# A change to a kernel

A Trainium2 kernel in Tile. Each change is traced through the code before it is run; then its result is given, and at the end why.

## The inputs

From the reference program:

~~~python
D_MODEL = 1024
BATCH = 1
SEQ = 1024
DEPTH = 1
DEC_BATCH = 1
DEC_SEQ = 1024
PAST_LEN = 128
N_MEM = 256
DA_HEADS = 4
DA_DH = D_MODEL // 16
DA_DV = 2 * DA_DH
DA_W = DA_HEADS * DA_DV
CV_W = D_MODEL // 4
CONV_K = 3
MX_HEADS = 4
MX_DH = D_MODEL // 16
MX_W = MX_HEADS * MX_DH
MIX_W = DA_W + CV_W + MX_W
QK_W = 2 * DA_HEADS * DA_DH
SPLITS = (QK_W, QK_W, DA_W, DA_W, CV_W, CV_W, CV_W, CV_W, MX_W, MX_W)
IN_W = sum(SPLITS)
ROPE_THETA = 500000.0
ROT_DIM = DA_DH // 4
Q_BLOCK = 128
ALPHA = (2 * DEPTH) ** 0.25
BETA = (8 * DEPTH) ** -0.25
LN_EPS = 1e-5
kernel_name = "hybrid_diffattn_shortconv_memxattn_encoder"
_first_inputs = setup_inputs
_narrow_inputs = setup_inputs
~~~

The reference program's inputs, by name, type and shape:

~~~text
x_prompt: float32 [1, 1024, 1024]
x_sample: float32 [1, 1024, 1024]
mem_prompt: float32 [1, 256, 1024]
mem_sample: float32 [1, 256, 1024]
in_ln_g: float32 [1024]
in_ln_b: float32 [1024]
w_in: float32 [1, 1024, 3584]
w_mem_kv: float32 [1, 1024, 512]
lam_q1: float32 [1, 64]
lam_k1: float32 [1, 64]
lam_q2: float32 [1, 64]
lam_k2: float32 [1, 64]
subln_g: float32 [1, 128]
conv_w: float32 [1, 3, 256]
w_o: float32 [1, 1024, 1024]
ln_g: float32 [1, 1024]
ln_b: float32 [1, 1024]
~~~

## The kernel

This version passes the check below. Parts that the changes do not touch are left out, as marked.

~~~python
import heapq
import math
from contextlib import ExitStack
import numpy as np
import concourse.bass as bass
import concourse.tile as tile
from concourse import mybir
from concourse.masks import make_identity
from concourse._compat import with_exitstack
F32 = mybir.dt.float32
F32R = mybir.dt.float32r
AF = mybir.ActivationFunctionType
ALU = mybir.AluOpType
AX = mybir.AxisListType
PSUM = bass.MemoryType.PSUM
DRAM = bass.MemoryType.DRAM
P = 128
D = 1024
S = 1024
HS = 512
KB = D // P
H = 4
DH = 64
NMEM = 256
ROT = 16
THETA = 500000.0
ALPHA = 2.0 ** 0.25
EPS = 1e-5
LAM_INIT = 0.8 - 0.6 * math.exp(0.0)
QSCALE = DH ** -0.5
Q0, K0, V0, G0 = 0, 512, 1024, 1536
CB, CC, CH, CG = 2048, 2304, 2560, 2816
QM, GM = 3072, 3328
MKV = 3584
X1, X2, X3 = 3000, 4200, 6200
PD = 1000
T0, T1 = 2500, 17000
N0, G1 = 14500, 2000
XL, Y1 = 24000, 3500
P2 = 2000
WS = 2500, 5000
# ... lines 42 to 77 stand in the diff
        self.t, self.n, self.due = 0.0, 0, []
    def pe(self, ns):
        self.t += ns
        while self.due and self.due[0][0] <= self.t:
            heapq.heappop(self.due)[2]()
    def after(self, ns, fn):
        done = []
        def once():
            if not done:
                done.append(True)
                fn()
        self.n += 1
        heapq.heappush(self.due, (self.t + ns, self.n, once))
        return once
# ... lines 92 to 96 left out
def encoder(ctx, tc, x0, x1, xt0, xt1, memt, wt, wo, cols, lam4, rope, ln_rows, y0, y1):
    nc = tc.nc
    X, XT, Y = (x0, x1), (xt0, xt1), (y0, y1)
    fl = Flow()
    after = fl.after
    ctx.enter_context(tc.manual_schedule())
    pool = ctx.enter_context(tc.tile_pool(name="sb", bufs=1))
# ... lines 104 to 115 stand in the diff
        G.tensor_scalar(out, x, scale, 1.0, op0=ALU.mult, op1=ALU.mult)
    def lo_of(out, x, hi, eng=None):
        (eng or V).tensor_tensor(out, x, hi.bitcast(F32), op=ALU.subtract)
    def flat(t, offset, ap):
        return bass.AP(tensor=t.tensor, offset=t.offset + offset, ap=ap)
    const = {}
    def constants():
        ident = const["ident"] = pool.tile([P, P], F32, name="ident")
        make_identity(nc, ident)
        ones = const["ones"] = pool.tile([P, 1], F32, name="ones")
        G.memset(ones, 1.0)
        mhalf = const["mhalf"] = pool.tile([P, 8], F32, name="mhalf")
# ... lines 128 to 135 stand in the diff
        V.tensor_scalar(gain, ccol[:, 22:23], 0.5 * (1.0 - LAM_INIT), None, op0=ALU.mult)
        cwh = const["cwh"] = pool.tile([P, 2, 3], F32, name="cwh")
        V.tensor_scalar(cwh, ccol[:, 16:22].rearrange("p (j k) -> p j k", j=2), 0.5, None, op0=ALU.mult)
        lpr = sb([P, 2, DH], F32, "sq", "lpr")
# ... lines 140 to 142 left out
        V.reduce_sum(ls, lpr, axis=AX.X)
        le = pool.tile([P, 2], F32, name="le")
        A.activation(le, ls, AF.Exp)
        lam = pool.tile([P, 1], F32, name="lam")
        V.tensor_scalar(lam, le[:, 0:1], le[:, 1:2], LAM_INIT, op0=ALU.subtract, op1=ALU.add)
        lamneg = const["lamneg"] = pool.tile([P, 1], F32, name="lamneg")
# ... lines 149 to 164 stand in the diff
                hT[n, k, half] = sb([P, HS], F32R, f"{n}{k}_{half}", f"hT{n}{k}_{half}")
    def row_stats(g, t, xt):
        st = stats[g]
        bs = sb([P, 2, 6], F32, "small", "bs")
        for j in range(2):
# ... lines 170 to 210 stand in the diff
        rows = sb([P, 2, HS], F32, tag, "strow")
        dma(rows, flat(st_d[g], half * HS, [[0, P], [S, 2], [1, HS]]))
        shifts = sb([P, 2, HS], F32, tag2, "shifts")
        c = slice(half * HS, half * HS + HS)
        def step(kb):
# ... lines 216 to 222 stand in the diff
            after(times[0], lambda: A.activation(shift, rows[:, 0], AF.Identity, bias=bk, scale=gk))
            after(times[0], lambda: V.scalar_tensor_tensor(x, x, gk, rows[:, 1], op0=ALU.mult, op1=ALU.mult))
            def close():
                if g:
                    G.tensor_tensor(x, x, shift, op=ALU.add)
                    hi_of(hi, x)
                else:
                    V.tensor_tensor(x, x, shift, op=ALU.add)
                    A.activation(hi, x, AF.Copy)
            after(times[1], close)
            after(times[2], lambda: lo_of(lo, x, hi))
        for kb in range(KB):
# ... lines 235 to 238 left out
            raws[key] = sb([P, D], F32, "wraw", "wraw")
# ... lines 240 to 242 left out
    def weights_split(key, eng=None, parts=1):
        if key not in split:
            weights_load(key)
            raw = raws.pop(key)
            wh = sb([P, D], F32R, "wh", "wh")
            wl = sb([P, D], F32R, "wl", "wl")
            halves = [slice(i * HS, (i + 1) * HS) for i in range(2)]
# ... lines 250 to 264 left out
    class Fillers:
# ... lines 266 to 279 left out
        def step(self):
# ... lines 281 to 294 left out
            if self.k == 0:
                keys = self.ahead(self.i)
                for old in [o for o in split if o not in keys[:2]]:
                    del split[old]
# ... lines 299 to 307 stand in the diff
            if name in ("MK", "MV"):
                hh, hl = memh[kb][:, 0], memh[kb][:, 1]
# ... lines 310 to 320 left out
            if self.k == KB:
                self.i += 1
                self.k = 0
                EVAC[name](ps, j, g, half)
            fl.pe(650)
            return True
# ... lines 327 to 365 stand in the diff
        A.activation(s, ps, AF.Copy)
        if half == 0:
# ... lines 368 to 374 stand in the diff
            A.activation(vt, pt, AF.Copy)
            after(1500, lambda: hi_of(vh, vt))
            after(3000, lambda: lo_of(vl, vt, vh))
            fl.pe(440)
        extra.append((fl.t + 3000, turn))
    def silu2(out, ps):
        th = sb([P, HS], F32, "ev", "tanh")
        A.activation(th, ps, AF.Tanh, scale=0.5)
        V.scalar_tensor_tensor(out, th, 1.0, ps, op0=ALU.add, op1=ALU.mult)
    def evac_gate(dst):
        def go(ps, j, g, half):
            s = sb([P, HS], F32, "ev", "gs")
            silu2(s, ps)
# ... lines 388 to 396 stand in the diff
        A.activation(s, ps, AF.Copy)
        cv["c", half] = s
    def evac_ch(ps, j, g, half):
# ... lines 400 to 414 left out
    def evac_cb(ps, j, g, half):
        y = cv["y"][:, half * HS:half * HS + HS]
        V.tensor_tensor(y, ps, y, op=ALU.mult)
    def evac_cg(ps, j, g, half):
        s2 = sb([P, HS], F32, "ev", "s2")
        silu2(s2, ps)
        y = cv["y"]
        def join():
            G.tensor_tensor(s2, s2, y[:, half * HS:half * HS + HS], op=ALU.mult)
            store(mix_d[g][half][4 + j], s2, 2000)
# ... lines 425 to 431 stand in the diff
        t, raw = memh[kb]
        A.activation(t[:, 0], raw, AF.Copy)
        lo_of(t[:, 1], raw, t[:, 0])
        memh[kb] = t
    def evac_mk(ps, j, g, half):
        s = sb([P, HS], F32, "ev", "mks")
        A.activation(s, ps, AF.Copy)
        store(km_d[j], s)
    def evac_mv(ps, j, g, half):
# ... lines 441 to 447 stand in the diff
            A.activation(o, pt, AF.Copy)
# ... lines 449 to 459 stand in the diff
            extra.remove(due)
            due[1]()
    class Job:
# ... lines 463 to 523 stand in the diff
                gt = sb([P, HS], F32, "gt", "gt")
# ... lines 525 to 626 stand in the diff
            A.activation(bot, po[DH:P, :], AF.Copy)
            if h % 2 == 0:
                self.og = sb([P, HS], F32, "og", "ogm")
            og = self.og
            V.tensor_tensor(og[r0:r0 + DH, :], po[0:DH, :], bot, op=ALU.add)
            if h % 2 == 1:
                gt = self.gt[p]
                V.scalar_tensor_tensor(og, og, 0.5, gt, op0=ALU.mult, op1=ALU.mult)
                store(mix_d[self.g][self.half][6 + p], og)
        def end_head(self):
            po = self.po
            self.sq = sb([P, HS], F32, "sq", "sq")
            A.activation(self.sq, po, AF.Square)
            self.og = sb([P, HS], F32, "og", "og")
# ... lines 641 to 647 stand in the diff
            V.scalar_tensor_tensor(ms, pr, 1.0 / P, r0, op0=ALU.mult, op1=ALU.mult)
            rs = sb([P, 4], F32, "small", "rs")
            G.tensor_tensor(ms, ms, r0, op=ALU.mult)
            G.tensor_scalar(ms, ms, 1.0, EPS, op0=ALU.mult, op1=ALU.add)
            G.tensor_tensor(ms, ms, const["mhalf"][:, 0:4], op=ALU.pow)
# ... lines 653 to 717 stand in the diff
        for n, step in enumerate(steps):
            for fn in step:
                fn()
            while done < total * (n + 1) // len(steps):
                fillers.step()
                done += 1
# ... lines 724 to 730 stand in the diff
            W[kb, n] = wh, wl
            def split():
                hi_of(wh, raw)
                after(1200, lambda: lo_of(wl, raw, wh))
            after(WS[n], split)
        for kb in range(KB):
# ... lines 737 to 744 left out
    class Out:
        def __init__(self, g, t):
            self.g, self.t = g, t
        def load(self):
# ... lines 749 to 758 stand in the diff
            self.late = after(1500, lambda: lo_of(self.ml, self.mr, self.mh))
# ... lines 760 to 766 stand in the diff
                after(2200 + 2000 * n, lambda c=c: G.tensor_tensor(xt[:, c], xt[:, c], ab[:, c], op=ALU.add))
        def passes(self, n, kb):
# ... lines 769 to 771 left out
            wh, wl = W[kb, n]
# ... lines 773 to 778 left out
                    self.bs = sb([P, 2, 6], F32, "small", "bso")
# ... lines 780 to 783 left out
        def finish(self):
            lg, lb = W["rows"][2:4]
            mv = sb([P, 2], F32, "small", "mvo")
            V.bn_aggr(mv, self.bs)
            ve = sb([P, 1], F32, "small", "veo")
            G.tensor_scalar(ve, mv[:, 1:2], 1.0, EPS, op0=ALU.mult, op1=ALU.add)
            G.tensor_tensor(ve, ve, const["mhalf"][:, 0:1], op=ALU.pow)
# ... lines 791 to 793 left out
            def scale(c):
# ... lines 795 to 798 left out
                else:
                    A.dma_start(dst, y[:, c])
            for n in range(2):
                c = slice(n * HS, n * HS + HS)
# ... lines 803 to 823 stand in the diff
        for g, names, halves in group:
            its += items(g, names, halves)
        until.append(len(its))
    outs = [Out(g, t) for g in range(2) for t in range(8)]
# ... lines 828 to 854 left out
    fillers = Fillers(its)
    early = []
    jobs = [Job(g, h, half) for g in range(2) for h in (0, 1, 2, 3, None) for half in range(2)]
# ... lines 858 to 861 left out
    for kb in range(1, KB):
# ... lines 863 to 872 left out
    for kb in range(KB):
# ... lines 874 to 878 left out
    for t in range(8):
        if t > 3:
            after(2500 + 1500 * (t - 4), lambda t=t: load_x(t))
        at = T0 + 1600 * t if t < 4 else T1 + 1600 * (t - 4)
# ... lines 883 to 889 stand in the diff
            xq.append(sb([P, 2, HS], F32, "e0", "xq"))
            dma(xq[k], xt0[2 * k * P:2 * (k + 1) * P, HS:S].rearrange("(k p) c -> p k c", p=P))
    after(XL, load_xt)
    after(T1 + 4 * 1600 + 4000, lambda: norm_rows(0, 1, G1, "e1", "cu", (Y1, Y1 + 1000, Y1 + 2500), xq))
    for kb in range(KB):
        early.append((N0 + 900 * kb, lambda kb=kb: norm_transpose(0, kb)))
    while fillers.i < n_first:
        fillers.step()
# ... lines 898 to 912 stand in the diff
        if n < 2:
            for i in range(4):
                after(1000 + 8000 * i, lambda t=4 * n + i: stats_step(t))
# ... lines 916 to 935 stand in the diff
def kernel(x_prompt, x_sample, mem_prompt, mem_sample, in_ln_g, in_ln_b, w_in, w_mem_kv,
           lam_q1, lam_k1, lam_q2, lam_k2, subln_g, conv_w, w_o, ln_g, ln_b):
    import concourse.bacc as bacc
    from concourse.bass_utils import run_bass_kernel_spmd
# ... lines 940 to 946 stand in the diff
    cols[:, 8:16] = a(in_ln_b).reshape(KB, P).T
    cols[:, 16:22] = a(conv_w)[0].reshape(3, 2, P).transpose(2, 1, 0).reshape(P, 6)
# ... lines 949 to 963 left out
~~~

## The check

Each version is built for the chip and then run in the instruction-level simulator with its race detector on. The run must end, and the outputs must be finite and agree with the reference within bounds. A version can fail by a data race, a semaphore race, a deadlock, NaN or inf, wrong values, a read of memory that it has not written, or a refusal by the build. The simulator fills memory that was never written with NaN and refuses most reads of bytes that still belong to an earlier tile. Tile gives a tile its slot at its first write; tiles of one tag take their slots in the order in which the code first writes them, while other ready work may be reordered; a deadlock over slots is found when the kernel is built.

## Change 1, to the kernel above

~~~diff
--- before.py
+++ after.py
@@ -42,36 +42,26 @@
 W0, W1 = 2500, 1500
 LAG = 2200
 FD = 800
+RD = 2500
 MD = 800
-SETS = (("A", 1), ("B", 1), ("N", 6), ("V", 4), ("G", 4), ("CB", 2), ("CC", 2), ("CH", 2), ("CG", 2),
+SETS = (("Q", 4), ("K", 4), ("V", 4), ("G", 4), ("CB", 2), ("CC", 2), ("CH", 2), ("CG", 2),
         ("QM", 2), ("GM", 2), ("MK", 2), ("MV", 2))
 TILE = {}
 for _n, _c in SETS:
     for _j in range(_c):
         TILE[_n, _j] = len(TILE)
 NT = len(TILE)
-def column_order():
-    hc = np.arange(8)[:, None] * DH
-    tiles = []
-    for off in (0, ROT // 2):
-        x = (hc + off + np.arange(ROT // 2)[None, :]).reshape(-1)
-        tiles.append(np.concatenate([Q0 + x, K0 + x]))
-    rest = (hc + ROT + np.arange(DH - ROT)[None, :]).reshape(-1)
-    tiles.extend(np.concatenate([Q0 + rest, K0 + rest]).reshape(6, P))
-    for base, n in ((V0, 4), (G0, 4), (CB, 2), (CC, 2), (CH, 2), (CG, 2), (QM, 2), (GM, 2), (MKV, 4)):
-        for j in range(n):
-            tiles.append(base + j * P + np.arange(P))
-    return np.concatenate(tiles)
+SWAP = list(range(8, 16)) + list(range(8)) + list(range(16, 32))
+MEMORDER = (0, 2, 1, 3)
 def rope_tables():
     inv = (np.float32(THETA) ** (-np.arange(0, ROT, 2, dtype=np.float32) / np.float32(ROT))).astype(np.float32)
     ang = np.arange(S, dtype=np.float32)[:, None] * inv[None, :]
-    out = np.zeros((2, P, 2, HS), np.float32)
-    for i, f in enumerate((np.cos, np.sin)):
-        t = f(ang).astype(np.float32).T
-        full = np.tile(t, (16, 1))
-        full[:64] *= np.float32(QSCALE)
-        out[0, :, i] = full[:, :HS]
-        out[1, :, i] = full[:, HS:]
+    cos, sin = np.cos(ang).astype(np.float32).T, np.sin(ang).astype(np.float32).T
+    out = np.zeros((P, 2, S), np.float32)
+    out[:, 0] = 1.0
+    for r in (0, DH):
+        out[r:r + 8, 0], out[r + 8:r + 16, 0] = cos, cos
+        out[r:r + 8, 1], out[r + 8:r + 16, 1] = -sin, sin
     return out
 class Flow:
     def __init__(self):
@@ -104,12 +94,13 @@
     dram = ctx.enter_context(tc.tile_pool(name="dr", bufs=1, space=DRAM))
     psS = ctx.enter_context(tc.tile_pool(name="psS", bufs=2, space=PSUM))
     psF = ctx.enter_context(tc.tile_pool(name="psF", bufs=1, space=PSUM))
-    psT = ctx.enter_context(tc.tile_pool(name="psT", bufs=1, space=PSUM))
+    psX = ctx.enter_context(tc.tile_pool(name="psX", bufs=1, space=PSUM))
     psO = ctx.enter_context(tc.tile_pool(name="psO", bufs=1, space=PSUM))
-    BUFS = dict(wraw=2, wh=2, wl=2, raw=2, kst=3, qraw=2, qd=3, vh=2, vl=2, e0=8, e1=1, tr=2, th=2, tl=2,
-                ev=4, gt=2, og=2, sq=1, rb=1, xt=2, r0=4, cu=1, cy=1, small=16)
+    BUFS = dict(wraw=2, wh=2, wl=2, kh=2, kl=2, qh=3, ql=3, vh=2, vl=2, e0=8, ev=5, gt=2, og=2, small=16)
     def sb(shape, dt, tag, name):
         return pool.tile(shape, dt, tag=tag, name=name, bufs=BUFS.get(tag, 1))
+    def bank(shape, name):
+        return psX.tile(shape, F32, tag="x", name=name)
     dma = nc.sync.dma_start
     V, G, A, T = nc.vector, nc.gpsimd, nc.scalar, nc.tensor
     def hi_of(out, x, scale=1.0):
@@ -128,8 +119,9 @@
         G.memset(mhalf, -0.5)
         ccol = const["ccol"] = pool.tile([P, 32], F32, name="ccol")
         dma(ccol, cols)
-        lamt = const["lamt"] = sb([P, 4, DH], F32, "rb", "lamt")
+        lamt = const["lamt"] = sb([P, 4, DH], F32, "gt", "lamt")
         dma(lamt, flat(lam4, 0, [[0, P], [DH, 4], [1, DH]]))
+        const["rope"] = pool.tile([P, 2, S], F32, name="ropet")
     def small_constants():
         ccol, lamt = const["ccol"], const["lamt"]
         gain = const["gain"] = pool.tile([P, 1], F32, name="gain")
@@ -149,16 +141,14 @@
         V.tensor_scalar(lamneg, lam, -1.0, None, op0=ALU.mult)
     def dt_(shape, name):
         return dram.tile(shape, F32, name=name)
-    qk_d = [dt_([16, DH, S], f"qk{g}") for g in range(2)]
     g_d = [dt_([H, P, S], f"gate{g}") for g in range(2)]
-    qm_d = [dt_([2, P, S], f"qm{g}") for g in range(2)]
     gm_d = [dt_([2, P, S], f"gm{g}") for g in range(2)]
     km_d = dt_([2, P, 2 * NMEM], "km")
     vm_d = dt_([4, P, NMEM], "vm")
     mix_d = [[dt_([KB, P, HS], f"mix{g}_{i}") for i in range(2)] for g in range(2)]
     st_d = [dt_([2, S], f"stat{g}") for g in range(2)]
-    stats = [pool.tile([P, 8, 2], F32, name=f"st{g}") for g in range(2)]
-    hT, W = {}, {("shift", g): pool.tile([P, 8], F32, name=f"shift{g}") for g in range(2)}
+    stats = [pool.tile([P, 2, 8], F32, name=f"st{g}") for g in range(2)]
+    hT, W = {}, {}
     def new_hT(half):
         for k in range(KB):
             for n in "hl":
@@ -170,41 +160,46 @@
             V.bn_stats(bs[:, j, :], xt[:, j * HS:(j + 1) * HS])
         mv = sb([P, 2], F32, "small", "mv")
         V.bn_aggr(mv, bs)
-        ve = sb([P, 1], F32, "small", "ve")
-        V.tensor_scalar(ve, mv[:, 1:2], EPS, None, op0=ALU.add)
-        V.tensor_scalar(st[:, t, 0:1], mv[:, 0:1], -1.0, None, op0=ALU.mult)
-        after(PD, lambda: G.tensor_tensor(st[:, t, 1:2], ve, const["mhalf"][:, 0:1], op=ALU.pow))
+        nm = sb([P, 2], F32, "small", "nm")
+        V.tensor_scalar(nm[:, 0:1], mv[:, 0:1], -1.0, None, op0=ALU.mult)
+        V.tensor_scalar(nm[:, 1:2], mv[:, 1:2], EPS, None, op0=ALU.add)
+        def finish():
+            G.tensor_tensor(st[:, 1, t:t + 1], nm[:, 1:2], const["mhalf"][:, 0:1], op=ALU.pow)
+            G.tensor_tensor(st[:, 0, t:t + 1], nm[:, 0:1], st[:, 1, t:t + 1], op=ALU.mult)
+        after(PD, finish)
     xs = []
     def load_x(t):
-        xs.append(sb([P, D], F32, ("kst", "kst", "kst", "qd", "qd", "qd", "cu", "cy")[t], "x"))
+        xs.append(sb([P, D], F32, ("kh", "kh", "kl", "kl", "vh", "vh", "vl", "vl")[t], "x"))
         dma(xs[t], X[0][t * P:(t + 1) * P, :])
     def norm_tile(t):
         st = stats[0]
-        V.tensor_scalar(xs[t], xs[t], st[:, t, 0:1], st[:, t, 1:2], op0=ALU.add, op1=ALU.mult)
+        A.activation(xs[t], xs[t], AF.Identity, bias=st[:, 0, t:t + 1], scale=st[:, 1, t:t + 1])
     def norm_transpose(half, kb):
         gcol, bcol = const["ccol"][:, 0:8], const["ccol"][:, 8:16]
         pt = psS.tile([P, S], F32, tag="s", name="pt")[:, 0:HS]
         for i in range(4):
             T.transpose(pt[:, i * P:(i + 1) * P], xs[4 * half + i][:, kb * P:(kb + 1) * P], const["ident"])
-        hf = sb([P, HS], F32, "xt", "hf")
+        hf = sb([P, HS], F32, "ev", "hf")
         A.activation(hf, pt, AF.Identity, bias=bcol[:, kb:kb + 1], scale=gcol[:, kb:kb + 1])
         hi_of(hT["h", kb, half], hf)
         lo_of(hT["l", kb, half], hf, hT["h", kb, half])
         fl.pe(440)
-    def keep_stats(g, t0, t1):
-        n, st, shift = t1 - t0, stats[g], W["shift", g]
-        G.tensor_tensor(shift, st[:, :, 0], st[:, :, 1], op=ALU.mult)
-        def keep():
-            for i, v in enumerate((shift[:, t0:t1], st[:, t0:t1, 1])):
-                dma(flat(st_d[g], i * S + t0 * P, [[1, P], [P, n]]), v)
-        after(1000, keep)
+    def keep_stats(g):
+        def turn():
+            pw = bank([16, P], "pst")
+            T.transpose(pw, stats[g].rearrange("p i t -> p (i t)"), const["ident"])
+            rw = sb([16, P], F32, "sq", "strw")
+            A.activation(rw, pw, AF.Copy)
+            fl.pe(110)
+            after(800, lambda: dma(st_d[g].rearrange("i (t c) -> (i t) c", c=P), rw))
+        extra.append((fl.t, turn))
     def stats_step(t):
         x = sb([P, D], F32, "cu" if t % 2 else "cy", "xs")
         dma(x, X[1][t * P:(t + 1) * P, :])
         def run():
             row_stats(1, t, x)
             if t == 7:
-                after(2000, lambda: keep_stats(1, 0, 8))
+                after(3000, lambda: keep_stats(1))
         after(5000, run)
     def norm_rows(g, half, gap, tag, tag2, times, xs=None):
         gcol, bcol = const["ccol"][:, 0:8], const["ccol"][:, 8:16]
@@ -216,7 +211,7 @@
             if xs:
                 x = xs[kb // 2][:, kb % 2]
             else:
-                x = sb([P, HS], F32, "xt", "xt")
+                x = sb([P, HS], F32, "ev", "xt")
                 dma(x, XT[g][kb * P:(kb + 1) * P, c])
             hi, lo = hT["h", kb, half], hT["l", kb, half]
             gk, bk, shift = gcol[:, kb:kb + 1], bcol[:, kb:kb + 1], shifts[:, kb % 2]
@@ -299,9 +294,6 @@
                 weights_split(key)
                 self.keys = keys
                 self.ps = self.next_bank(f"p{name}")
-                if name == "A":
-                    rot["cs"] = sb([P, 2, HS], F32, "raw", "cs")
-                    dma(rot["cs"], rope[half])
             wh, wl = split[key]
             kb, ps = self.k, self.ps
             k = slice(kb * P, (kb + 1) * P)
@@ -327,39 +319,32 @@
         def next_bank(self, name):
             self.bank ^= 1
             return psF.tile([P, HS], F32, tag=f"f{self.bank}", name=name)
-        def side_bank(self, shape, name):
-            return psF.tile(shape, F32, tag=f"f{self.bank ^ 1}", name=name)
         def left(self):
             return sum(KB for it in self.items[self.i:] if it[0] != "do") - self.k
     def store(dst, src, ns=1500):
         after(ns, lambda: dma(dst, src))
-    rot = {}
-    def evac_a(ps, j, g, half):
-        cs = rot["cs"]
-        t = [sb([P, HS], F32, "ev", f"rt{i}") for i in range(2)]
-        V.tensor_tensor(t[0], ps, cs[:, 0], op=ALU.mult)
-        V.tensor_tensor(t[1], ps, cs[:, 1], op=ALU.mult)
-        rot["a"] = cs, t
-    def evac_b(ps, j, g, half):
-        cs, t = rot["a"]
-        u = [sb([P, HS], F32, "ev", f"ru{i}") for i in range(2)]
-        V.tensor_tensor(u[0], ps, cs[:, 1], op=ALU.mult)
-        V.tensor_tensor(u[1], ps, cs[:, 0], op=ALU.mult)
+    QT, KT = {}, {}
+    def rotated(ps, half, scale, outs):
+        c, r = slice(half * HS, half * HS + HS), const["rope"]
+        sw = sb([P, HS], F32, "ev", "sw")
+        V.stream_shuffle(sw, ps, SWAP)
+        t = sb([P, HS], F32, "ev", "rt")
+        V.tensor_tensor(t, ps, r[:, 0, c], op=ALU.mult)
+        hi, lo = outs
         def join():
-            G.tensor_tensor(t[0], t[0], u[0], op=ALU.subtract)
-            G.tensor_tensor(t[1], u[1], t[1], op=ALU.add)
-            for i in range(2):
-                store(qk_d[g][:, 48 + 8 * i:56 + 8 * i, half * HS:half * HS + HS], t[i], 2500)
+            G.tensor_tensor(sw, sw, r[:, 1, c], op=ALU.mult)
+            G.tensor_tensor(t, t, sw, op=ALU.add)
+            after(RD, lambda: A.activation(hi, t, AF.Copy, scale=scale))
+            after(RD + 1000, lambda: V.scalar_tensor_tensor(
+                lo, t, scale, hi.bitcast(F32), op0=ALU.mult, op1=ALU.subtract))
         after(1500, join)
-    def evac_n(ps, j, g, half):
-        s = sb([P, HS], F32, "ev", "qks")
-        A.activation(s, ps, AF.Copy, scale=QSCALE if j < 3 else 1.0)
-        r, i = 0, j // 3
-        while r < P:
-            n, o = divmod((j % 3) * P + r, 48)
-            cnt = min(48 - o, P - r)
-            store(qk_d[g][8 * i + n, o:o + cnt, half * HS:half * HS + HS], s[r:r + cnt, :])
-            r += cnt
+    def evac_q(ps, j, g, half):
+        QT[g, j, half] = [sb([P, HS], F32R, tag, tag) for tag in ("qh", "ql")]
+        rotated(ps, half, QSCALE, QT[g, j, half])
+    def evac_k(ps, j, g, half):
+        if (g, j) not in KT:
+            KT[g, j] = [sb([P, S], F32R, tag, tag) for tag in ("kh", "kl")]
+        rotated(ps, half, 1.0, [t[:, half * HS:half * HS + HS] for t in KT[g, j]])
     vhl = {}
     def evac_v(ps, j, g, half):
         s = sb([P, HS], F32, "ev", "vs")
@@ -368,7 +353,7 @@
             vhl[g, j] = (sb([P, 8, P], F32R, "vh", "vh"), sb([P, 8, P], F32R, "vl", "vl"))
         vh, vl = (t[:, 4 * half:4 * half + 4, :] for t in vhl[g, j])
         def turn():
-            pt = fillers.side_bank([P, 4, P], "pvt")
+            pt = bank([P, 4, P], "pvt")
             for i in range(4):
                 T.transpose(pt[:, i, :], s[:, i * P:(i + 1) * P], const["ident"])
             vt = sb([P, 4, P], F32, "ev", "vt")
@@ -388,9 +373,17 @@
             store(dst[g][j, :, half * HS:half * HS + HS], s, 2500)
         return go
     def evac_qm(ps, j, g, half):
-        s = sb([P, HS], F32, "ev", "qms")
-        A.activation(s, ps, AF.Copy, scale=QSCALE)
-        store(qm_d[g][j, :, half * HS:half * HS + HS], s)
+        if j:
+            hi, lo = [sb([P, HS], F32R, tag, tag) for tag in ("qh", "ql")]
+        else:
+            if half == 0:
+                cv["qm"] = [sb([P, S], F32R, tag, tag) for tag in ("kh", "kl")]
+            hi, lo = [t[:, half * HS:half * HS + HS] for t in cv["qm"]]
+        QT[g, "m", j, half] = hi, lo
+        t = sb([P, HS], F32, "ev", "qms")
+        A.activation(t, ps, AF.Copy, scale=QSCALE)
+        after(1500, lambda: hi_of(hi, t))
+        after(3000, lambda: lo_of(lo, t, hi))
     cv = {}
     def evac_cc(ps, j, g, half):
         s = sb([P, HS], F32, "ev", "ccs")
@@ -425,7 +418,7 @@
         after(2000, join)
     memh = []
     def load_mem(kb):
-        raw = sb([P, HS], F32, ("th", "tl", "og", "gt")[kb % 4], "mraw")
+        raw = sb([P, HS], F32, ("th", "tl", "og", "cu")[kb % 4], "mraw")
         dma(raw, memt[kb])
         memh.append([sb([P, 2, HS], F32R, "e0", "memh"), raw])
     def split_mem(kb):
@@ -441,7 +434,7 @@
         s = sb([P, HS], F32, "ev", "mvs")
         A.activation(s, ps, AF.Copy)
         def turn():
-            pt = fillers.side_bank([P, 4, P], "pmt")
+            pt = bank([P, 4, P], "pmt")
             for i in range(4):
                 T.transpose(pt[:, i, :], s[:, i * P:(i + 1) * P], const["ident"])
             o = sb([P, 4, P], F32, "ev", "mvo")
@@ -449,11 +442,11 @@
             fl.pe(440)
             store(vm_d.rearrange("t p c -> p t c")[:, :, j * P:(j + 1) * P], o)
         extra.append((fl.t + 2000, turn))
-    EVAC = dict(A=evac_a, B=evac_b, N=evac_n, V=evac_v, G=evac_gate(g_d), CB=evac_cb, CC=evac_cc, CH=evac_ch,
+    EVAC = dict(Q=evac_q, K=evac_k, V=evac_v, G=evac_gate(g_d), CB=evac_cb, CC=evac_cc, CH=evac_ch,
                 CG=evac_cg, QM=evac_qm, GM=evac_gate(gm_d), MK=evac_mk, MV=evac_mv)
     extra = []
     def run_extra():
-        while extra and (5 if fillers.i < n_first else 3) <= fillers.k:
+        while extra:
             due = min(extra, key=lambda x: x[0])
             if due[0] > fl.t:
                 return
@@ -463,61 +456,25 @@
         def __init__(self, g, h, half):
             self.g, self.h, self.half = g, h, half
             self.mem = h is None
-            self.t = {}
-            self.tiles, self.qd, self.k, self.late, self.fresh = [], {}, None, [], []
-        def load_keys(self):
-            g, h = self.g, self.h
-            if self.mem:
-                self.kraw = sb([P, 4, NMEM], F32, "raw", "kmraw")
-                for i in range(2):
-                    dma(self.kraw[i * DH:(i + 1) * DH],
-                        flat(km_d, g * NMEM, [[2 * NMEM, DH], [DH * 2 * NMEM, 4], [1, NMEM]]))
-                self.vraw = sb([P, 2, NMEM], F32, "raw", "vmraw")
-                dma(self.vraw, vm_d[2 * g:2 * g + 2].rearrange("t p c -> p t c"))
-            else:
-                self.kraw = []
-                for c in range(2):
-                    raw = sb([P, S], F32, "raw", "kraw")
-                    dma(raw, flat(qk_d[g], (8 + 2 * h + c) * DH * S, [[0, 2], [S, DH], [1, S]]))
-                    self.kraw.append(raw)
-        def split_keys(self, c):
-            if self.mem:
-                if c == 0:
-                    ks = sb([P, 4, NMEM], F32R, "kst", "kmst")
-                    hi_of(ks, self.kraw)
-                    raw = self.kraw
-                    self.fresh.append(after(LAG, lambda: lo_of(ks[64:128], raw[64:128], ks[64:128], G)))
-                    self.k = [ks]
-                else:
-                    v = sb([P, 8, 2, DH], F32R, "kst", "vmst")
-                    raw = self.vraw.rearrange("p t (h d) -> p (t h) d", d=DH)
-                    hi_of(v[:, :, 0, :], raw)
-                    self.late.append(after(LAG, lambda: lo_of(v[:, :, 1, :], raw, v[:, :, 0, :])))
-                    self.k.append(v)
-            else:
-                if c == 0:
-                    self.k = []
-                ks = sb([P, S], F32R, "kst", "kst")
-                raw = self.kraw[c]
-                hi_of(ks, raw)
-                self.fresh.append(after(LAG, lambda: lo_of(ks[64:128, :], raw[64:128, :], ks[64:128, :], G)))
-                self.k.append(ks)
-        def load_q(self, i):
-            if self.mem:
-                raw = sb([P, 4, P], F32, "qraw", "qmraw")
-                for r in range(2):
-                    dma(raw[r * DH:(r + 1) * DH],
-                        flat(qm_d[self.g], self.half * HS + i * P, [[S, DH], [DH * S, 4], [1, P]]))
-            else:
-                raw = sb([P, HS], F32, "qraw", "qraw")
-                dma(raw, flat(qk_d[self.g], (2 * self.h + i) * DH * S + self.half * HS, [[0, 2], [S, DH], [1, HS]]))
-            self.qd[i] = raw
-        def split_q(self, i):
-            raw = self.qd[i]
-            qd = sb([P, 2] + list(raw.shape[1:]), F32R, "qd", "qd")
-            hi_of(qd[:, 0], raw)
-            self.fresh.append(after(LAG, lambda: lo_of(qd[:, 1], raw, qd[:, 0], V if self.mem else G)))
-            self.qd[i] = qd
+            self.tiles, self.late = [], []
+        def load_memory(self):
+            g = self.g
+            self.kraw = sb([P, 2, NMEM], F32, "ev", "kmraw")
+            dma(self.kraw, km_d.rearrange("j p c -> p j c")[:, :, g * NMEM:(g + 1) * NMEM])
+            self.vraw = sb([P, 2, NMEM], F32, "ev", "vmraw")
+            dma(self.vraw, vm_d[2 * g:2 * g + 2].rearrange("t p c -> p t c"))
+        def split_memory(self):
+            kh, kl = sb([P, 2, NMEM], F32R, "kmh", "kmh"), sb([P, 2, NMEM], F32R, "kml", "kml")
+            A.activation(kh, self.kraw, AF.Copy)
+            v = sb([P, 8, 2, DH], F32R, "vm", "vmst")
+            raw = self.vraw.rearrange("p t (h d) -> p (t h) d", d=DH)
+            hi_of(v[:, :, 0, :], raw)
+            def low():
+                lo_of(kl, self.kraw, kh)
+                lo_of(v[:, :, 1, :], raw, v[:, :, 0, :])
+            after(LAG, low)
+            self.k = kh, kl
+            self.v = v
         def load_gates(self):
             self.gt = []
             for p in range(2 if self.mem else 1):
@@ -525,102 +482,104 @@
                 src = gm_d[self.g][p] if self.mem else g_d[self.g][self.h]
                 dma(gt, src[:, self.half * HS:self.half * HS + HS])
                 self.gt.append(gt)
-        def score(self, qt, c):
+        def score(self, qt):
+            if self.mem:
+                return self.score_mem(qt)
+            g, h = self.g, self.h
+            ps = [psS.tile([P, S], F32, tag="s", name="ps") for c in range(2)]
+            (qh, ql), (kh, kl) = QT[g, h, self.half], KT[g, h]
+            for j in range(2):
+                n = slice(j * HS, j * HS + HS)
+                for i, (q, k) in enumerate(((qh, kh), (qh, kl), (ql, kh))):
+                    for c in range(2):
+                        r = slice(c * DH, c * DH + DH)
+                        T.matmul(ps[c][:, n], q[r, qt * P:(qt + 1) * P], k[r, n], start=i == 0, stop=i == 2)
+            if qt == 0:
+                self.r0 = sb([P, 4], F32, "r0", "r0")
+            sm = sb([P, 2], F32, "small", "sm")
+            mx = sb([P, 2], F32, "small", "mx")
+            e = [sb([P, S], F32, f"e{c}", f"e{c}") for c in range(2)]
+            for c in range(2):
+                V.tensor_reduce(mx[:, c:c + 1], ps[c], AX.X, ALU.max, negate=True)
+                A.activation(e[c], ps[c], AF.Exp, bias=mx[:, c:c + 1], accum_out=sm[:, c:c + 1])
+            r = sb([P, 2], F32, "small", "r")
+            def combine():
+                st = sb([P, 1], F32, "small", "ssum")
+                V.reciprocal(r, sm)
+                V.tensor_scalar(st, sm[:, 0:1], r[:, 1:2], const["lamneg"], op0=ALU.mult, op1=ALU.mult)
+                V.tensor_copy(self.r0[:, qt:qt + 1], r[:, 0:1])
+                V.scalar_tensor_tensor(e[0], e[1], st, e[0], op0=ALU.mult, op1=ALU.add)
+            self.late.append(after(4500, combine))
+            self.tiles.append(e[0])
+            fl.pe(1400)
+        def score_mem(self, qt):
             ps = psS.tile([P, S], F32, tag="s", name="ps")
-            while self.fresh:
-                self.fresh.pop(0)()
-            if self.mem:
-                for h in range(H):
-                    for t in range(2):
-                        T.matmul(ps[:, h * NMEM:(h + 1) * NMEM], self.qd[qt][:, t, h, :], self.k[0][:, h, :],
-                                 start=t == 0, stop=t == 1)
-                mx = sb([P, 4], F32, "small", "mxm")
-                V.tensor_reduce(mx, ps.rearrange("p (h m) -> p h m", h=4), AX.X, ALU.max, negate=True)
-                e = sb([P, S], F32, "e0", "em")
-                sm = sb([P, 4], F32, "small", "smm")
-                for h in range(H):
-                    s = slice(h * NMEM, (h + 1) * NMEM)
-                    A.activation(e[:, s], ps[:, s], AF.Exp, bias=mx[:, h:h + 1], accum_out=sm[:, h:h + 1])
-                r = sb([P, 4], F32, "small", "rm")
-                def norm(h):
-                    if h == 0:
-                        V.reciprocal(r, sm)
-                    s = slice(h * NMEM, (h + 1) * NMEM)
-                    G.tensor_scalar(e[:, s], e[:, s], r[:, h:h + 1], 1.0, op0=ALU.mult, op1=ALU.mult)
-                for h in range(H):
-                    self.late.append(after(2500 + MD * h, lambda h=h: norm(h)))
-                self.tiles.append(e)
-                fl.pe(900)
-                return
-            if c == 0 and qt == 0:
-                self.r0 = sb([P, 4], F32, "r0", "r0")
-            if c == 0:
-                self.sm = sb([P, 2], F32, "small", "sm")
-                self.mx = sb([P, 2], F32, "small", "mx")
-                self.e = []
+            kh, kl = self.k
             for j in range(2):
-                for t in range(2):
-                    T.matmul(ps[:, j * HS:j * HS + HS], self.qd[c][:, t, qt * P:(qt + 1) * P],
-                             self.k[c][:, j * HS:j * HS + HS], start=t == 0, stop=t == 1)
-            mx, sm = self.mx, self.sm
-            V.tensor_reduce(mx[:, c:c + 1], ps, AX.X, ALU.max, negate=True)
-            ec = sb([P, S], F32, f"e{c}", f"e{c}")
-            A.activation(ec, ps, AF.Exp, bias=mx[:, c:c + 1], accum_out=sm[:, c:c + 1])
-            self.e.append(ec)
-            if c == 1:
-                e = self.e
-                r = sb([P, 2], F32, "small", "r")
-                def combine():
-                    st = sb([P, 1], F32, "small", "ssum")
+                qh, ql = QT[self.g, "m", j, self.half]
+                for i, (q, k) in enumerate(((qh, kh), (qh, kl), (ql, kh))):
+                    for c in range(2):
+                        r = slice(c * DH, c * DH + DH)
+                        n = c * HS + j * NMEM
+                        T.matmul(ps[:, n:n + NMEM], q[r, qt * P:(qt + 1) * P], k[r, j, :], start=i == 0, stop=i == 2)
+            mx = sb([P, 4], F32, "small", "mxm")
+            V.tensor_reduce(mx, ps.rearrange("p (h m) -> p h m", h=4), AX.X, ALU.max, negate=True)
+            e = sb([P, S], F32, "e0", "em")
+            sm = sb([P, 4], F32, "small", "smm")
+            for h in range(H):
+                s = slice(h * NMEM, (h + 1) * NMEM)
+                A.activation(e[:, s], ps[:, s], AF.Exp, bias=mx[:, h:h + 1], accum_out=sm[:, h:h + 1])
+            r = sb([P, 4], F32, "small", "rm")
+            def norm(h):
+                if h == 0:
                     V.reciprocal(r, sm)
-                    V.tensor_scalar(st, sm[:, 0:1], r[:, 1:2], const["lamneg"], op0=ALU.mult, op1=ALU.mult)
-                    V.tensor_copy(self.r0[:, qt:qt + 1], r[:, 0:1])
-                    V.scalar_tensor_tensor(e[0], e[1], st, e[0], op0=ALU.mult, op1=ALU.add)
-                self.late.append(after(3500, combine))
-                self.tiles.append(e[0])
-            fl.pe(860)
-        def turn(self, u):
+                s = slice(h * NMEM, (h + 1) * NMEM)
+                G.tensor_scalar(e[:, s], e[:, s], r[:, h:h + 1], 1.0, op0=ALU.mult, op1=ALU.mult)
+            for h in range(H):
+                self.late.append(after(3000 + MD * h, lambda h=h: norm(h)))
+            self.tiles.append(e)
+            fl.pe(800)
+        def turn(self, s):
             while self.late:
                 self.late.pop(0)()
-            pt = psT.tile([P, HS], F32, tag="t", name="pt")
-            for i in range(4):
-                T.transpose(pt[:, i * P:(i + 1) * P], self.tiles[i][:, u * P:(u + 1) * P], const["ident"])
-            tr = sb([P, HS], F32, "tr", "tr")
-            A.activation(tr, pt, AF.Copy)
-            th = sb([P, HS], F32R, "th", "th")
-            tl = sb([P, HS], F32R, "tl", "tl")
-            self.t[u] = th, tl
+            b = 2 * (MEMORDER[s] if self.mem else s)
+            pt = psS.tile([P, S], F32, tag="s", name="pt")
+            for u in range(2):
+                for i in range(4):
+                    T.transpose(pt[:, u * HS + i * P:u * HS + (i + 1) * P],
+                                self.tiles[i][:, (b + u) * P:(b + u + 1) * P], const["ident"])
+            th = sb([P, S], F32R, "th", "th")
+            tl = sb([P, S], F32R, "tl", "tl")
             def halves():
-                A.activation(th, tr, AF.Copy)
-                self.t[u] = th, tl, after(900, lambda: lo_of(tl, tr, th))
-            self.t[u] = th, tl, after(1400, halves)
-            fl.pe(440)
-        def av(self, u):
-            while len(self.t[u]) > 2:
-                th, tl, fn = self.t[u]
-                self.t[u] = th, tl
+                A.activation(th, pt, AF.Copy)
+                self.t = th, tl, after(1200, lambda: lo_of(tl, pt, th))
+            self.t = th, tl, after(400, halves)
+            fl.pe(880)
+        def av(self, s):
+            while len(self.t) > 2:
+                fn = self.t[2]
+                self.t = self.t[:2]
                 fn()
-            th, tl = self.t.pop(u)
+            th, tl = self.t
+            if s == 0 or self.mem:
+                self.po = psO.tile([P, HS], F32, tag="o", name="po")
+            for u in range(2):
+                c = slice(u * HS, u * HS + HS)
+                if self.mem:
+                    v = self.v[:, u * 4 + s].rearrange("p s d -> p (s d)")
+                    T.matmul(self.po, v, th[:, c], start=u == 0, stop=False)
+                    T.matmul(self.po, v, tl[:, c], start=False, stop=u == 1)
+                else:
+                    k, end = 2 * s + u, s == 3 and u == 1
+                    vh, vl = vhl[self.g, self.h]
+                    T.matmul(self.po, vh[:, k, :], th[:, c], start=k == 0, stop=False)
+                    T.matmul(self.po, vl[:, k, :], th[:, c], start=False, stop=False)
+                    T.matmul(self.po, vh[:, k, :], tl[:, c], start=False, stop=end)
+            fl.pe(920 if self.mem else 1380)
             if self.mem:
-                h, kb = u // 2, u % 2
-                if kb == 0:
-                    self.po = psO.tile([P, HS], F32, tag="o", name="po")
-                v = self.k[1][:, kb * 4 + h].rearrange("p s d -> p (s d)")
-                T.matmul(self.po, v, th, start=kb == 0, stop=False)
-                T.matmul(self.po, v, tl, start=False, stop=kb == 1)
-                if kb == 1:
-                    self.end_mem(h)
-                fl.pe(432)
-            else:
-                if u == 0:
-                    self.po = psO.tile([P, HS], F32, tag="o", name="po")
-                vh, vl = vhl[self.g, self.h]
-                T.matmul(self.po, vh[:, u, :], th, start=u == 0, stop=False)
-                T.matmul(self.po, vl[:, u, :], th, start=False, stop=False)
-                T.matmul(self.po, vh[:, u, :], tl, start=False, stop=u == 7)
-                fl.pe(648)
-                if u == 7:
-                    self.end_head()
+                self.end_mem(s)
+            elif s == 3:
+                self.end_head()
         def end_mem(self, h):
             po, p, r0 = self.po, h // 2, (h % 2) * DH
             bot = sb([DH, HS], F32, "sq", "bot")
@@ -641,7 +600,7 @@
             V.scalar_tensor_tensor(self.og, po, const["gain"], self.gt[0], op0=ALU.mult, op1=ALU.mult)
             extra.append((fl.t + 5000, self.rms))
         def rms(self):
-            pr = fillers.side_bank([P, 4], "pr")
+            pr = bank([P, 4], "pr")
             for i in range(4):
                 T.matmul(pr[:, i:i + 1], self.sq[:, i * P:(i + 1) * P], const["ones"], start=True, stop=True)
             ms, r0 = sb([P, 4], F32, "small", "ms"), self.r0
@@ -653,65 +612,43 @@
             G.tensor_tensor(rs, ms, r0, op=ALU.mult)
             g, h, half, og = self.g, self.h, self.half, self.og
             rd = dram.tile([4, P], F32, name=f"rd{g}_{h}_{half}")
-            rb = sb([P, HS], F32, "rb", "rb")
             def rows():
-                pw = fillers.side_bank([4, P], "pw")
+                pw = bank([4, P], "pw")
                 T.transpose(pw, rs, const["ident"])
                 rw = sb([4, P], F32, "sq", "rw")
                 V.tensor_copy(rw, pw)
                 fl.pe(110)
                 after(1500, lambda: dma(rd, rw))
-                after(5000, lambda: dma(rb, flat(rd, 0, [[0, P], [1, HS]])))
+                after(5000, lambda: spread())
+                def spread():
+                    self.rb = sb([P, HS], F32, "sq", "rb")
+                    dma(self.rb, flat(rd, 0, [[0, P], [1, HS]]))
                 def fin():
-                    G.tensor_tensor(og, og, rb, op=ALU.mult)
+                    G.tensor_tensor(og, og, self.rb, op=ALU.mult)
                     store(mix_d[g][half][h], og)
                 after(9500, fin)
             extra.append((fl.t + 6000, rows))
             fl.pe(100)
-    def job_steps(job, before, nxt):
-        prev, prev2 = before
+    def job_steps(job, prev, nxt):
         out = []
-        def add(*fns):
-            out.append([f for f in fns if f])
-        def pf(fn, *a):
-            return lambda: fn(*a)
-        def av(j, u):
-            return pf(j.av, u) if j else None
-        def tu(u):
-            return pf(prev.turn, u) if prev else None
-        new_head = nxt and not (nxt.g == job.g and nxt.h == job.h)
+        memory = nxt and nxt.mem and not job.mem
         for s in range(4):
-            if job.mem:
-                sc = [[pf(job.score, s, 0)], []]
-                if s < 3:
-                    sc[0].append(pf(job.split_q, s + 1))
-                    if s < 2:
-                        sc[0].append(pf(job.load_q, s + 2))
-            else:
-                sc = [[pf(job.score, s, c)] for c in range(2)]
+            out.append([lambda s=s: job.score(s)])
+            out.append([])
+            if prev:
+                out.append([lambda s=s: prev.turn(s)])
+                out.append([])
+                out.append([lambda s=s: prev.av(s)])
+            if prev and s == (0 if prev.mem else 1):
+                out[-1].append(prev.load_gates)
             if s == 1:
-                if prev:
-                    sc[0].append(prev.load_gates)
-                if nxt and new_head:
-                    sc[0].append(nxt.load_keys)
-            if s == 2 and nxt:
-                sc[1].append(pf(nxt.load_q, 0))
-                sc[1].append(pf(nxt.load_q, 1))
-                if new_head:
-                    sc[1].append(pf(nxt.split_keys, 0))
-            if s == 3 and nxt:
-                sc[0].append(pf(nxt.split_q, 0))
-                if new_head:
-                    sc[1].append(pf(nxt.split_keys, 1))
-                else:
-                    sc[1].append(lambda: setattr(nxt, "k", job.k))
-                if not nxt.mem:
-                    sc[1].append(pf(nxt.split_q, 1))
-            for i in range(2):
-                u = 2 * s + i
-                add(*sc[i])
-                add(av(prev2, 6 + i) if s == 0 else av(prev, u - 2), tu(u))
-        return [x for x in out if x]
+                if memory:
+                    out[-1].append(nxt.load_memory)
+            if s == 2 and memory:
+                out[-1].append(nxt.split_memory)
+            if s == 3 and nxt and nxt.mem and job.mem:
+                out[-1].append(lambda: (setattr(nxt, "k", job.k), setattr(nxt, "v", job.v)))
+        return out
     def run(steps, until):
         total = fillers.left() - sum(KB for it in fillers.items[until:] if it[0] != "do")
         done = 0
@@ -724,7 +661,7 @@
                 run_extra()
     def load_wo(n, gap):
         def step(kb):
-            raw = sb([P, HS], F32, "ev" if n else "xt", "woraw")
+            raw = sb([P, HS], F32, "ev", "woraw")
             dma(raw, wo[kb * P:(kb + 1) * P, n * HS:(n + 1) * HS])
             wh = sb([P, HS], F32R, f"h{kb}_{n}", f"woh{kb}_{n}")
             wl = sb([P, HS], F32R, f"l{kb}_{n}", f"wol{kb}_{n}")
@@ -749,10 +686,10 @@
             g, t = self.g, self.t
             self.mr = sb([P, KB, P], F32, "wraw", "mraw")
             dma(self.mr, mix_d[g][t // 4].rearrange("k p c -> p k c")[:, :, (t % 4) * P:(t % 4 + 1) * P])
-            self.xt = sb([P, D], F32, ("raw", "raw", "cu", "cy", "e1", "kst", "e0", "e0")[t] if g == 0 else "e0", "xr")
+            self.xt = sb([P, D], F32, ("kh", "kl", "cu", "cy", "e1", "kh", "e0", "e0")[t] if g == 0 else "e0", "xr")
             dma(self.xt, X[g][t * P:(t + 1) * P, :])
         def prepare(self):
-            tags = ("e1", "kst") if (self.g, self.t) == (0, 1) else ("vh", "vl")
+            tags = ("e1", "kl") if (self.g, self.t) == (0, 1) else ("vh", "vl")
             self.mh = sb([P, KB, P], F32R, tags[0], "mixh")
             A.activation(self.mh, self.mr, AF.Copy)
             self.ml = sb([P, KB, P], F32R, tags[1], "mixl")
@@ -760,7 +697,7 @@
         def residual(self):
             xt, st = self.xt, stats[self.g]
             ag, ab = W["rows"][0:2]
-            A.activation(xt, xt, AF.Identity, bias=W["shift", self.g][:, self.t:self.t + 1], scale=st[:, self.t, 1:2])
+            A.activation(xt, xt, AF.Identity, bias=st[:, 0, self.t:self.t + 1], scale=st[:, 1, self.t:self.t + 1])
             after(1000, lambda: V.tensor_tensor(xt, xt, ag, op=ALU.mult))
             for n in range(2):
                 c = slice(n * HS, n * HS + HS)
@@ -803,21 +740,20 @@
                 after(FD * n, lambda c=c: centre(c))
                 after(FD * (2 + n), lambda c=c: scale(c))
     def items(g, names, halves):
-        return [(n.rstrip("0123456789"), int(n.lstrip("ABCGHKMNQV") or 0), g, half)
+        return [(n.rstrip("0123456789"), int(n.lstrip("BCGHKMQV") or 0), g, half)
                 for n in names.split() for half in halves]
-    first = "A B N0 N3 V0"
-    last = "QM0 QM1 GM0 GM1 G3"
-    both = (0, 1)
+    both, last, tail = (0, 1), "G3 QM0 QM1 GM0 GM1", "GM0 GM1 CB1 CG1"
     plan = [
-        [(0, "N1 N4", both)], [(0, "N2 N5 V1", both)], [(0, "G1 CC0 CH0", both)], [(0, "CB0 CG0 V2", both)],
-        [(0, "G2 CC1 CH1", both)], [(0, "CB1 CG1 V3", both)], [(0, last, (0,))], [(0, last, (1,))],
-        [(1, first, (0,)), (1, first, (1,))], [(1, "G0 N1", both)],
-        [(1, "N4 N2", both)], [(1, "N5 V1", both)], [(1, "G1 CC0", both)], [(1, "CH0 V2", both)],
-        [(1, "G2 CB0", both)], [(1, "CG0 V3", both)], [(1, "QM0 QM1 G3", both)], [(1, "CC1 CH1", both)],
-        [(1, "GM0 GM1 CB1 CG1", (0,))], [(1, "GM0 GM1 CB1 CG1", (1,))],
+        [(0, "V0 G0", (1,)), (0, "K1", both)], [(0, "Q1 V1 CC0", both)], [(0, "G1 CH0 CB0", both)],
+        [(0, "CG0 Q2 K2 V2", both)], [(0, "G2 CC1 CH1", both)], [(0, "CB1 Q3 K3 V3", both)],
+        [(0, "CG1", both), (0, last, (0,))], [(0, last, (1,))],
+        [(1, "Q0 K0 V0 G0 G1", (0,))], [(1, "G1 G0 V0 K0 Q0", (1,))],
+        [(1, "K1 V1", both)], [(1, "Q1 CC0", both)], [(1, "CH0 CB0", both)], [(1, "Q2 K2 V2", both)],
+        [(1, "G2 CG0", both)], [(1, "Q3 K3 V3", both)], [(1, "G3 QM0", both), (1, "QM1", (0,))],
+        [(1, "QM1", (1,)), (1, "CC1 CH1", both)], [(1, tail, (0,))], [(1, tail, (1,))],
     ]
     its = [("MK", 0, 0, 0), ("MK", 1, 0, 0), ("MV", 0, 0, 0), ("MV", 1, 0, 0)]
-    its += items(0, first, (0,)) + items(0, first + " G0", (1,)) + items(0, "G0", (0,))
+    its += items(0, "V0 G0 Q0 K0", (0,)) + items(0, "K0 Q0", (1,))
     n_first = len(its)
     until = []
     for group in plan:
@@ -883,7 +819,8 @@
         after(at, lambda t=t: row_stats(0, t, xs[t]))
         if t < 4:
             after(at + 1700, lambda t=t: norm_tile(t))
-    after(T1 + 4 * 1600 + 1000, lambda: keep_stats(0, 4, 8))
+    after(T1 + 4 * 1600 + 1500, lambda: keep_stats(0))
+    after(T1, lambda: dma(const["rope"], rope))
     xq = []
     def load_xt():
         for k in range(4):
@@ -898,15 +835,7 @@
         run_extra()
         while early and early[0][0] <= fl.t:
             early.pop(0)[1]()
-        if fillers.k == 4 and fillers.i == n_first - 3:
-            jobs[0].load_keys()
-            jobs[0].load_q(0)
-            jobs[0].load_q(1)
-        if fillers.k == 6 and fillers.i == n_first - 2:
-            for c in range(2):
-                jobs[0].split_keys(c)
-                jobs[0].split_q(c)
-    before = [None, None]
+    prev = None
     for n, job in enumerate(jobs):
         if n == 19:
             load_wo(0, W0)
@@ -916,20 +845,19 @@
         if n in (7, 8):
             new_hT(n - 7)
             norm_rows(1, n - 7, 3300, *(("cu", "cy") if n == 8 else ("cy", "cu")), (X1, X2, X3))
-        run(job_steps(job, before, jobs[n + 1] if n + 1 < len(jobs) else None), until[n])
-        before = [job, before[0]]
-    last_job = jobs[-1]
-    for u in range(10):
-        if u == 2:
-            last_job.load_gates()
-        if u < 2:
-            before[1].av(6 + u)
-        else:
-            last_job.av(u - 2)
-        if u < 8:
-            last_job.turn(u)
-        for k in range(4):
+        run(job_steps(job, prev, jobs[n + 1] if n + 1 < len(jobs) else None), until[n])
+        prev = job
+    for s in range(4):
+        if s == 0:
+            prev.load_gates()
+        prev.turn(s)
+        for k in range(6):
             fillers.step()
+            run_extra()
+        prev.av(s)
+        for k in range(3):
+            fillers.step()
+            run_extra()
     while not fillers.done():
         fillers.step()
     fl.flush()
@@ -940,7 +868,7 @@
     def a(v):
         return np.asarray(v)
     w = np.concatenate([a(w_in)[0], a(w_mem_kv)[0]], axis=1)
-    wt = w[:, column_order()].reshape(KB, P, NT, P).transpose(2, 1, 0, 3).reshape(NT, P, KB * P)
+    wt = w.reshape(KB, P, NT, P).transpose(2, 1, 0, 3).reshape(NT, P, KB * P)
     memt = np.concatenate([a(mem_prompt)[0].T, a(mem_sample)[0].T], axis=1).reshape(KB, P, 2 * NMEM)
     cols = np.zeros((P, 32), np.float32)
     cols[:, 0:8] = a(in_ln_g).reshape(KB, P).T
~~~

### Trace

1. Hunks in order.
 - Constants, `SETS`, `SWAP`, `MEMORDER`, rope tables [128, 2, 1024].
 - Pools: `psT` becomes `psX` (tag "x"). `BUFS` drops raw, kst, qraw, qd, e1, tr, th, tl, sq, rb, xt, r0, cu, cy; adds kh, kl, qh, ql; `ev` becomes 5.
 - Constants: `lamt` in "gt", new `const["rope"]`.
 - Stats: layout [P, 2, 8], mean times rstd kept in place, `keep_stats` by a transpose.
 - Evacuation: Q/K rotated by `stream_shuffle`, kept in SBUF as `QT`/`KT`; QM likewise; side banks become `bank`.
 - Job: three-product scores on 64-row slices, combine at 4500, turn in `psS`, av in pairs, one job of lag instead of two.
 - `rb` in "sq"; new `job_steps`, `plan`, tail loop; `wt` without column reorder.

2. PSUM. `psS` holds 2 tiles of 4096 bytes, 4 banks; `psF` f0 and f1, 2; `psX` 1; `psO` 1. That is 8 of 8.

3. SBUF against the passing version.
 - Removed: raw 8192, kst 12288, qraw 4096, qd 12288, tr 4096, rb 2048, xt 4096 = 47104 bytes.
 - Added: kh 8192, kl 8192, qh 6144, ql 6144, ev 2048, kmh 2048, kml 2048, vm 4096, ropet 8192 = 47104.
 - th and tl go from 2 of 2048 to 1 of 4096, no change. The shift tiles and three r0 slots are saved. The total does not grow, so space closes.

4. Rotation. `SWAP` maps rows 0..7 to 8..15 and back within each 32 rows, and the others to themselves. The table has -sin at rows 0..7 and 64..71, sin at 8..15 and 72..79, zero elsewhere; so rows 32..47 are shuffled but multiplied by zero. The source is PSUM and the output fp32 SBUF, on VectorE, which may read PSUM. The two gpsimd operations touch only SBUF. The values are right.

5. Are Q and K split before the first score? The last prefetch items are K0 half 1, then Q0 half 1. After K0's evacuation come nine `fl.pe(650)` calls, 5850 ns. `join` is popped at 1950, hi at 4550, lo is due at 5450 and popped at 5850, before `jobs[0].score(0)`. `plan[9]` also ends "K0 Q0", with the same distance. Closed.

6. Slots of kh/kl (2) and qh/ql (3). K2 in `plan[3]` takes K0's slot, last read in job 1; K3 in `plan[5]` takes K1's, last read in job 3; qm in `plan[6]` takes K2's, job 5; g1's K0 in `plan[8]` takes K3's, job 7. For Q: Q1 half 1 in `plan[1]` takes Q0 half 0's slot (job 0); QM1 half 1 in `plan[7]` takes Q3 half 0's (job 6); g1's Q0 half 0 in `plan[8]` takes Q3 half 1's (job 7). Every reader is written earlier.

7. Scores. The c = 0 and c = 1 products lie on different row tiles but go to different `psS` tiles, or in `score_mem` to columns `c * HS` apart in one tile, hence different banks. The Trainium skill's PSUM page makes the start flag clear a whole bank per quadrant; in `score_mem` the j = 0 group of a bank has finished before j = 1 starts there, so nothing is lost. Head 2j + c lands at column block 2c + j, and `MEMORDER` (0, 2, 1, 3) inverts that.

8. Turn and av, with th and tl single. `av(s)` calls the pending split, then issues matmuls; `turn(s+1)` comes after. `lo_of(tl, pt, th)` has one PSUM input, within the page's limit. `pt` is fully read before the next score asks for two `psS` slots. Closed.

9. "sq" with one slot. `end_head` writes sq, `rms` reads it 5000 later, then rw, then rb 5000 after rows, read at 9500. In step 9 the memory job's `bot` comes after about 8 fillers plus 1680, roughly 6900 ns, past the 5000 of `rms`. Later bots are about 9100 apart and fall around rw and rb without a visible inversion, though the margin is a matter of about 1000 ns.

10. r0. `self.r0 = sb([P, 4], F32, "r0", "r0")` is requested at qt 0 of each head job. `BUFS.get(tag, 1)` now yields 1, where the earlier dictionary said `r0=4`. Who writes and who reads?
 - First write of job n's tile: `V.tensor_copy(self.r0[:, qt:qt + 1], r[:, 0:1])` in `combine`, due 4500 after `score(0)`.
 - Last reads of job n's tile: in `rms`, `V.scalar_tensor_tensor(ms, pr, 1.0 / P, r0, ...)`, then `G.tensor_tensor(ms, ms, r0, ...)` and `G.tensor_tensor(rs, ms, r0, ...)`. `rms` is queued by `extra.append((fl.t + 5000, self.rms))` in `end_head`, called by `av(3)`.

11. By hand. Step 0: job 0 scores; its r0 takes the only slot. Step 1: job 1's `score(0)` opens the step; prev.turn(0), prev.av(0) and `score(1)` add 880, 1380 and 1400, plus fillers at 650 each. `plan[1]` has six items, 48 fillers over 20 entries, so 4500 passes within s = 0 or s = 1. `combine` of job 1 then asks for an r0 slot. Job 0's `av(3)` is the last entry of step 1, and `rms` is 5000 later still. So r0 of job 1 is first written while r0 of job 0 has readers yet to come.

12. Could something free the slot earlier? The release of job 0's tile depends on all its accessors, `rms` included. The copy sits on VectorE ahead of `lo_of(tl, pt, th)` for job 0's turns 1 to 3; those feed job 0's matmuls, then `end_head`, then `rms`. ScalarE/VectorE queues are strict FIFO by the Trainium skill's PSUM page. With the order as written, which `tc.manual_schedule()` suggests, the copy waits for `rms`, and `rms` waits for work behind the copy: a cycle. Moving the copy behind all of that would avoid it, and no printed line does so. Job 2 and each later head job repeat the pattern.

13. Weighing. Space, banks, rotation, score layout and Q/K slots all close. The "sq" sharing is tight but ordered. The r0 tag, reduced to one slot while two jobs' tiles overlap in every head step, is a slot cycle independent of run-time timing, met at job 1. The forecast is a deadlock found at build; the doubt left is whether the builder delays the small copy.

Verdict before the run: it deadlocks (chance of passing: 21 in 100).

### Result

The version deadlocked.

~~~text
DeadlockException: Deadlock detected!
Tile r0_1134 (needed by I-1191, InstTensorCopy from kernel.py::510) is waiting for a slot of tag 'r0' (without tag= or offset=, a tile's tag is its name) of pool 'sb' (bufs=1); all of that tag's slots are held by r0_831.
Tile wraw_1328 (needed by I-1329, InstDMACopy from kernel.py::237) is waiting for a slot of tag 'wraw' (without tag= or offset=, a tile's tag is its name) of pool 'sb' (bufs=2); all of that tag's slots are held by wraw_1155, wraw_646.
If the tiles on a line above must be live at the same time, raise bufs= for their tag or give some of them another tag.
  line 888, in kernel: with tile.TileContext(nc) as tc:
~~~

## Trying a fix

Steps 10 to 12 found it: r0_1134, first written by job 1's `V.tensor_copy` in `combine` (I-1191), waits on r0_831, job 0's tile, still awaiting `rms`. The wraw line is likely a consequence. Restoring `r0=4` covers the overlapping jobs.

~~~diff
--- before.py
+++ after.py
@@ -97,5 +97,5 @@
     psX = ctx.enter_context(tc.tile_pool(name="psX", bufs=1, space=PSUM))
     psO = ctx.enter_context(tc.tile_pool(name="psO", bufs=1, space=PSUM))
-    BUFS = dict(wraw=2, wh=2, wl=2, kh=2, kl=2, qh=3, ql=3, vh=2, vl=2, e0=8, ev=5, gt=2, og=2, small=16)
+    BUFS = dict(wraw=2, wh=2, wl=2, kh=2, kl=2, qh=3, ql=3, vh=2, vl=2, e0=8, ev=5, gt=2, og=2, r0=4, small=16)
     def sb(shape, dt, tag, name):
         return pool.tile(shape, dt, tag=tag, name=name, bufs=BUFS.get(tag, 1))
~~~

Job 1 can take its own r0 slot while job 0 waits for `rms`, and four slots also cover a third job whose `combine` comes near an older `rms`. The tiles are tiny and the passing version held four. The remaining risk is a hidden second deadlock, chiefly over `sq`: in step 9 of the schedule a `bot` seems to fall between the request for `rb` and its read in `fin`. Chance of passing: 66 in 100.

The patched version passed the check.

The pass confirms that the one-slot "r0" tag was the fault, and that the shared "sq" slot raises no second one in the check; the patched version was not run on a chip. The patch cures the fault. It gives up three small slots and no part of the change. Two or three slots were not tried, so the need for a fourth is unproven.

## Why change 1 failed

The deciding rule, that a tile gets its slot at its first write and waits while other tiles hold all slots of its tag, is in the task's terms. In the starting kernel the `r0` tiles of successive head jobs overlapped too, with one more job of lag, and it was protected by `r0=4`, which the rewritten `BUFS` dropped, so that `BUFS.get(tag, 1)` fell back to one.

On a chip. The build stops while the instructions are being ordered, so no program exists and nothing reaches a chip.

The trace in hindsight. The forecast was right, by the real cause. Steps 10 to 12 decided it.

Step 9, "about 8 fillers plus 1680, roughly 6900 ns": step 8's last entry adds 2 fillers and `fl.pe(920)` precedes `end_mem`, so 10 fillers (6500) plus 800 + 880 + 920 give about 9100. Its "without a visible inversion" is doubtful too: by the same count the second `bot` is written at about 18400, after `rb` is requested and before `fin` reads it.

Step 12's "job 0's turns 1 to 3" holds but is one short, since turn 0's low half follows the copy as well. False in step 12 is "each later head job repeat the pattern", and step 13's "in every head step": job 10 does not, since job 7's `rms` falls in step 9.

Step 12 leaned on a guess about `manual_schedule`; the message bears the guess out. The patched version keeps the shared "sq" slot and passes, so that doubt closes for the check. Step 3's sum, 47104 bytes each way, recounts.

To carry over. When a change rewrites a dictionary of slot counts whose lookup has a default, compare it key by key with the old one. For each dropped key still in use, check whether the next tile's first write is queued ahead of work that the old tile's last reader needs.
